# A change to a kernel

A Trainium2 kernel in raw Bass. Each change is traced through the code before it is run; then its result is given, and at the end why.

## The inputs

From the reference program:

~~~python
D_MODEL = 1024
BATCH = 1
SEQ = 256
DEPTH = 1
N_META = 16
LEAD = 128
N_PAD = LEAD - N_META
M_HEADS = 4
M_HEAD_DIM = D_MODEL // M_HEADS
M_INNER = M_HEADS * M_HEAD_DIM
CONV_W = 4
CHUNK = 64
F_BIAS_LO = 3.0
F_BIAS_HI = 6.0
A_HEADS = 8
A_HEAD_DIM = D_MODEL // (2 * A_HEADS)
A_VDIM = 2 * A_HEAD_DIM
A_INNER = A_HEADS * A_VDIM
Q_BLOCK = 128
N_EXPERTS = 16
N_GROUPS = 4
EXPERTS_PER_GROUP = N_EXPERTS // N_GROUPS
TOP_K = 2
D_EXPERT = D_MODEL
DN_ALPHA = (2 * DEPTH) ** 0.25
DN_BETA = (8 * DEPTH) ** -0.25
LN_EPS = 1e-5
NEG = -1e30
SPLITS = (M_INNER, M_INNER, M_HEADS, M_HEADS, A_INNER, A_INNER, A_INNER, D_MODEL, D_MODEL)
D_IN = 7176
kernel_name = 'hybrid_mlstm_diffattn_groupmoe_block'
~~~

The reference program's inputs, by name, type and shape:

~~~text
x: float32 [1, 256, 1024]
meta_tokens: float32 [16, 1024]
ln_in_g: float32 [1024]
ln_in_b: float32 [1024]
w_in: float32 [1, 1024, 7176]
conv_w: float32 [1, 4, 1024]
conv_b: float32 [1, 1024]
wq_m: float32 [1, 4, 256, 256]
wk_m: float32 [1, 4, 256, 256]
wv_m: float32 [1, 4, 256, 256]
b_i: float32 [1, 4]
b_f: float32 [1, 4]
m_norm_g: float32 [1, 1024]
lam_q1: float32 [1, 64]
lam_k1: float32 [1, 64]
lam_q2: float32 [1, 64]
lam_k2: float32 [1, 64]
a_norm_g: float32 [1, 128]
w_branch_m: float32 [1, 1024, 1024]
w_branch_a: float32 [1, 1024, 1024]
w_out: float32 [1, 1024, 1024]
ln1_g: float32 [1, 1024]
ln1_b: float32 [1, 1024]
ln2_g: float32 [1, 1024]
ln2_b: float32 [1, 1024]
w_router: float32 [1024, 16]
router_bias: float32 [16]
w_gate_e: float32 [1, 16, 1024, 1024]
w_up_e: float32 [1, 16, 1024, 1024]
w_down_e: float32 [1, 16, 1024, 1024]
~~~

## The kernel

This version passes the check below. Parts that the changes do not touch are left out, as marked.

~~~python
import math
from contextlib import ExitStack
import concourse.bass as bass
from concourse import mybir
F32 = mybir.dt.float32
F32R = mybir.dt.float32r
I32 = mybir.dt.int32
BF16 = mybir.dt.bfloat16
ALU = mybir.AluOpType
ACT = mybir.ActivationFunctionType
AX = mybir.AxisListType
P = 128
D = 1024
KB = D // P
META = 16
T = 256
S = META + T
# ... lines 18 to 20 left out
AH, AD, AV = 8, 64, 128
# ... lines 22 to 32 left out
XM, OG, KA, QA, VA, GA, GB, WM, WA = range(9)
COLUMN = {XM: 0, OG: 1024, QA: 2056, KA: 3080, VA: 4104, GA: 5128, GB: 6152}
MATRICES = [XM, OG, "heads", KA, QA, VA, GA, GB, WM, WA, "out"]
PIECES = 2 * KB
NBUF = 4
# ... lines 38 to 56 left out
def build(ctx, nc, x, meta, ln_in_g, ln_in_b, w_in, conv_w, conv_b, wq, wk, wv, b_i, b_f, m_norm_g,
# ... lines 58 to 90 left out
    minus_half = perm("minus_half", [P, 2 * AH])
# ... lines 92 to 94 left out
    chan = perm("chan", [P, 81])
# ... lines 96 to 117 left out
    rinv = perm("rinv", [P, 2, TT, 2])
    ssq, vea, rstda = (nc.alloc_sbuf_tensor_at(n, [P, TT * AH], F32, offset=stats8_at + 64 * i)
                       for i, n in enumerate(("ssq", "vea", "rstda")))
    AHEAD = 144 + S
    ahead_w = nc.alloc_sbuf_tensor_at("ahead_w", [P, AHEAD], BF16, offset=mrow_at)
# ... lines 123 to 130 stand in the diff
    rows_in = at("rows_in", [P, 2, D], F + 12288)
    HB = 4
    hfull = at("hfull", [P, HB, S], F + 55616)
    nmr0 = at("nmr0", [P, 1], F + 59968)
    lamv = at("lamv", [P, 4, AD], F + 23168)
    lamp = at("lamp", [P, 2, AD], F + 24192)
# ... lines 137 to 139 left out
    qm = at("qm", [P, KB, T], F)
# ... lines 141 to 147 left out
    before = at("before", [P, P], F + 39072)
# ... lines 149 to 154 left out
    wgt = at("wgt", [P, 2, 3, T], F + 29248)
# ... lines 156 to 159 left out
    qa = at("qa", [P, KB, T], F + 12288)
    sg = at("sg", [P, KB, T], F + 20480)
    vat = at("vat", [P, KB, S], F + 28672)
    oall = at("oall", [P, TT, D], F + 28672)
    att2 = at("att2", [P, P], F + 37376)
    ka = at("ka", [P, KB, S], F + 38720)
# ... lines 166 to 175 stand in the diff
    mg_hi = at("mg_hi", [P, KB, T], 0, F32R)
    mg_lo = at("mg_lo", [P, KB, T], 8192, F32R)
    h1 = at("h1", [P, TT, D], 17408)
    down_y = (at("down_y0", [P, 2, D], F + 8192), at("down_y1", [P, 2, D], F + 24576))
    ht = at("ht", [P, KB, T], F)
# ... lines 181 to 184 left out
    logit_parts = at("logit_parts", [P, T], F + 2048)
# ... lines 186 to 218 left out
    ps = nc.alloc_psum_tensor("ps", [P, 8, 512], F32)
    turned1 = ps[:, 0:4, :].rearrange("p a (b c) -> p (a b) c", c=T)
# ... lines 221 to 245 left out
    s.h_odd = nc.alloc_semaphore("h_odd")
    s.x1_ready = nc.alloc_semaphore("x1_ready")
    s.h_hi = nc.alloc_semaphore("h_hi")
    s.h_lo = nc.alloc_semaphore("h_lo")
    s.wif_split = nc.alloc_semaphore("wif_split")
    s.if_done = nc.alloc_semaphore("if_done")
# ... lines 252 to 257 stand in the diff
    s.hp_done = nc.alloc_semaphore("hp_done")
    s.hp_act = nc.alloc_semaphore("hp_act")
    s.conv_first = nc.alloc_semaphore("conv_first")
    s.gates_ready = nc.alloc_semaphore("gates_ready")
# ... lines 262 to 289 left out
    s.o_copied = nc.alloc_semaphore("o_copied")
# ... lines 291 to 293 left out
    s.ya_ready = nc.alloc_semaphore("ya_ready")
    s.ym_t = nc.alloc_semaphore("ym_t")
    s.ym_hi_s = nc.alloc_semaphore("ym_hi_s")
    s.ym_lo_s = nc.alloc_semaphore("ym_lo_s")
# ... lines 298 to 305 stand in the diff
    s.resid_done = nc.alloc_semaphore("resid_done")
    s.var1 = nc.alloc_semaphore("var1")
    s.rstd1 = nc.alloc_semaphore("rstd1")
    s.h1_ready = nc.alloc_semaphore("h1_ready")
# ... lines 310 to 345 left out
    evac = [nc.alloc_semaphore(f"evac_{n}") for n in range(9)]
# ... lines 347 to 352 left out
    META_ROWS = slice(32, 32 + META)
# ... lines 354 to 369 left out
    def piece(section, blk, kh):
        a = slot_of(section)
        return raw[:, a, 4 * kh:4 * kh + 4, bass.ds(blk * P, P)]
    def half_row(section, n):
        half, k = divmod(n, KB)
        if section == "out" and half:
            quarter, pair = divmod(k, 4)
            c0 = 512 + 256 * quarter
            return raw[:, slot_of(section), 2 * pair:2 * pair + 2, c0:c0 + 256]
        return raw[:, slot_of(section), k, 512 * half:512 * half + 512]
    def ring_row(buf, section, n):
        if section == "out" and n >= KB:
            return buf[:, n % NBUF, :].rearrange("p (a c) -> p a c", c=256)
        return buf[:, n % NBUF, :]
    OUT_PART = ((0, 512), (512, 256), (768, 256))
    def out_bank(part, t):
        return ps[:, 4 + 2 * t + part % 2, 0:OUT_PART[part][1]]
    FIRST_PIECE = {OG: PIECES * OG, "out": OUT_BASE}
# ... lines 388 to 393 stand in the diff
    @block.sync
    def _(sp):
        dram = {WM: w_bm[0], WA: w_ba[0], "out": w_out[0]}
        free = {KA: ("lo", 1), QA: ("lo", 2), VA: ("heads", 0), GA: ("lo", 3), GB: ("lo", 4),
                WM: ("lo", 5), WA: ("lo", 6), "out": ("lo", 7)}
        for j in range(3):
            src = meta if j == 0 else x[0, P * (j - 1):P * j, :]
            sp.dma_start(xt[0:src.shape[0], j, :], src).then_inc((s.x_in0, s.x_in1, s.x_in2)[j], 16)
        sp.wait_ge(s.x_in1, 16)
        for m, what in enumerate(MATRICES):
# ... lines 404 to 418 left out
            if what == "heads":
# ... lines 420 to 422 left out
                continue
            if what in free:
                kind, done = free[what]
                if kind == "lo":
                    sp.wait_ge(s.lo_ready, PIECES * done)
                else:
                    sp.wait_ge(s.hp_done, HEAD_GROUPS)
            for q in range(4):
                if what == XM:
# ... lines 432 to 434 left out
                    continue
                if what in dram:
                    src = rows_of(dram[what], q)
                else:
                    src = rows_of(w_in[0, :, COLUMN[what]:COLUMN[what] + D], q)
                sp.dma_start(raw_quarter(m % 3, q), src).then_inc(raw_in[m % 3][q], 16)
        sp.dma_start(flat(down_x[:]), flat(four_rows(w_down[0, 1], 0))).then_inc(down_x_in, 16)
        for j, (w, done) in enumerate(((w_gate, 8), (w_up, 9), (w_down, 10))):
# ... lines 443 to 448 left out
            sp.wait_ge(s.lo_ready, PIECES * done)
# ... lines 450 to 452 left out
            if j == 0:
                sp.wait_ge(evac[WM], KB + 2)
                sp.dma_start(flat(up_x_right[1][:]), flat(four_rows(w_up[0, 1], 1)[:, 2:4, :])).then_inc(up_x_in[2], 16)
                sp.dma_start(flat(down_y[0][:]), flat(four_rows(w_down[0, 1], 1)[:, 0:2, :])).then_inc(down_y_in[0], 16)
        sp.wait_ge(s.pieces_used, OUT_BASE + PIECES + NBUF)
# ... lines 458 to 541 left out
    def _(pool):
# ... lines 543 to 579 left out
        pool.sem_inc(s.xc_ready, 2)
# ... lines 581 to 598 left out
        pool.tensor_copy(ahead_w[:, META:META + P], ahead_b[:]).then_inc(s.masks_ready, 1)
# ... lines 600 to 617 left out
    def _(act):
# ... lines 619 to 624 left out
        for narrow, wide in ((ident_b, ident), (late_b, late), (ahead_b, ahead), (before_b, before)):
            act.copy(narrow[:], wide[:]).then_inc(s.masks_ready, 1)
        act.wait_ge(s.nmr_ready, 1)
        act.activation(xt[:, 1, :], xt[:, 1, :], ACT.Identity, bias=nmr0[:], scale=rstd[:, 1:2]).then_inc(s.x1_ready, 1)
        def split(section, blk, odd):
            for kh in range(2):
                if section == XM:
                    act.wait_ge(raw_in[0][blk // 2], 16)
                elif isinstance(blk, int) and blk == 0:
                    for q in (2 * kh, 2 * kh + 1):
                        act.wait_ge(raw_in[slot_of(section)][q], 16 * lap_of(section))
                act.wait_ge(s.pieces_used, blk * 2 + (PIECES * section + kh + 1))
# ... lines 637 to 659 stand in the diff
                    split(section, blk + 1, (blk + 1) % 2)
                    evacuate(section, blk, blk % 2)
                    if extra:
                        extra(blk, blk % 2)
            else:
                with act.Fori(0, KB // 2 - 1) as i:
                    for j in range(2):
                        split(section, i * 2 + (j + 1), (j + 1) % 2)
                        evacuate(section, i * 2 + j, j)
                        if extra:
                            extra(i * 2 + j, j)
            split(section, KB - 1, 1)
            evacuate(section, KB - 2, 0)
            if extra:
                extra(KB - 2, 0)
            if following in (OG, "out"):
                split_half_row(following, 0)
                split_half_row(following, 1)
            elif following is not None:
                split(following, 0, 0)
            evacuate(section, KB - 1, 1)
            if extra:
                extra(KB - 1, 1)
        def split_half_row(section, n):
            if n < KB and n % 2 == 0:
                act.wait_ge(raw_in[slot_of(section)][n // 2], 16 * lap_of(section))
            act.wait_ge(s.pieces_used, FIRST_PIECE[section] + n + 1)
            act.copy(ring_row(whi, section, n), half_row(section, n)).then_inc(s.hi_ready, 1)
        def conv_first(blk, odd):
            act.wait_ge(evac[XM], blk + 3)
            act.activation(xc[:, blk, :], xm[:, blk, 0:S], ACT.Identity, bias=chan[:, C_CONVB + blk:C_CONVB + blk + 1],
                           scale=c_conv(0, blk)).then_inc(s.conv_first, 1)
        def conv_sigmoid(behind, odd):
# ... lines 693 to 697 left out
            act.activation(csig[:, odd, :], xc[:, bass.ds(blk, 1), :], ACT.Sigmoid).then_inc(s.conv_sig, 1)
        split(XM, 0, 0)
        def full_half(k):
# ... lines 701 to 703 left out
            act.activation(hfull[:, k % HB, :], ps[:, 4 + k % 4, 0:S], ACT.Identity, bias=chan[:, C_LNB + k:C_LNB + k + 1],
                           scale=chan[:, C_LNG + k:C_LNG + k + 1]).then_inc(s.h_odd, 1)
        def high_half(k):
            act.wait_ge(s.h_odd if k % 2 else s.h_even, k // 2 + 1)
            act.copy(hi_h[:, k, :], hfull[:, k % HB, :]).then_inc(s.h_hi, 1)
# ... lines 709 to 715 left out
        def output_gate(half):
            act.wait_ge(s.pieces_used, PIECES * OG + KB * (half + 1) + NBUF)
            for t in range(TT):
                act.activation(ot[:, t, 512 * half:512 * half + 512], ps[:, OG_BANK[half][t], :], ACT.Sigmoid
                               ).then_inc(evac[OG], 1)
        act.wait_ge(s.hres_ready, TT)
        for blk in range(KB):
# ... lines 723 to 725 left out
            if blk == 0:
                act.wait_ge(s.gates_in, 48)
                act.copy(wif_parts[:, :, 0:MH], wif[:, :, MH:2 * MH]).then_inc(s.wif_split, 1)
                act.copy(wif_parts[:, :, 32:32 + MH], wif[:, :, 0:MH]).then_inc(s.wif_split, 1)
# ... lines 730 to 738 left out
        for g in range(16):
# ... lines 740 to 744 left out
            if g % 2 == 0:
                act.copy(qm[:, g // 2, :], ps[:, 4 + g % 4, 0:T]).then_inc(s.hp_act, 1)
            else:
                act.mul(km[:, g // 2, :], ps[:, 4 + g % 4, 0:S], MD ** -0.5).then_inc(s.hp_act, 1)
            if g == 3:
                act.wait_ge(s.scan_e, 1)
                act.activation(scan[:, 1, SCAN:], gtmp[:, 1, :], ACT.Exp, scale=-1.0).then_inc(s.act, 1)
# ... lines 752 to 758 left out
        for v in range(8):
# ... lines 760 to 767 left out
            act.copy(vm[:, st, h, 0:MD], ps[:, 4 + v % 4, 0:MD]).then_inc(s.hp_act, 1)
# ... lines 769 to 779 left out
        def keep_values(g):
# ... lines 781 to 784 left out
            act.copy(va[rows, st, 512 * half:512 * half + 512], ps[0:n, VA_BANK[g], :]).then_inc(s.va_ready, 1)
# ... lines 786 to 789 left out
        stream(VA, GA, left_values)
        def softmax_exp(h):
# ... lines 792 to 795 left out
            for t, (c0, n) in ((1, (144, S)), (0, (0, 144))):
                for half in range(2):
                    last = act.activation(ea[:, h % 2, half, c0:c0 + n], ps[:, 4 + 2 * (h % 2) + half, c0:c0 + n],
# ... lines 799 to 801 left out
        def squares(h):
            act.wait_ge(s.o_copied, h + 1)
            for t in range(TT):
                if h + t:
                    act.wait_ge(s.o_squared, TT * h + t)
                act.activation(junk[:], oall[:, t, P * h:P * h + P], ACT.Square,
                               accum_out=ssq[:, t * AH + h:t * AH + h + 1]).then_inc(s.o_squared, 1)
# ... lines 809 to 812 left out
        split(GA, 1, 1)
        softmax_exp(1)
        for h in range(AH):
# ... lines 816 to 818 left out
            act.copy(att[:], ps[:, 0, 0:3 * P]).then_inc(s.at_act, 1)
            if h + 2 < KB:
                split(GA, h + 2, h % 2)
            elif h + 2 == KB:
                split(GB, 0, 0)
            evacuate(GA, h, h % 2)
            if h + 2 < AH:
                softmax_exp(h + 2)
# ... lines 827 to 844 stand in the diff
                act.wait_ge(s.merged_s, blk + 3)
                act.copy(mg_hi[:, blk, :], merged[:, blk, :]).then_inc(s.mg_hi_s, 1)
        stream(WA, "out", merged_hi)
        merged_hi(KB, 0)
        for n in range(2, PIECES):
            split_half_row("out", n)
        act.activation(table_load[:], neglam[0:1, :], ACT.Exp)
        for b in range(4):
            act.wait_ge(s.ht_t1, b + 1)
            act.copy(ht[:, 2 * b:2 * b + 2, :], turned1[:, 2 * b:2 * b + 2, :]).then_inc(s.ht_ready, 1)
        act.wait_ge(s.ht_t1, 5)
        act.copy(logit_parts[:], ps[:, 0, 0:T]).then_inc(s.ht_ready, 1)
# ... lines 857 to 861 left out
        for t in range(TT):
            act.activation(h1[:, t, :], h1[:, t, :], ACT.Identity, bias=nmr[:, t:t + 1],
                           scale=rstd[:, t:t + 1]).then_inc(s.h1_ready, 1)
        act.wait_ge(s.gath_done, 1)
        act.copy(xsb[:], ps[:, B_GATH, :]).then_inc(s.xsb_ready, 1)
        act.wait_ge(s.units_ready, 1)
        count = act.value_load(total[:], min_val=NE, max_val=UNITS - 2)
        with act.Fori(0, count) as u:
            act.wait_ge(s.gate_used, u * 4 + 4)
            act.activation(hs[:], ps[:, B_GATE, :], ACT.Sigmoid).then_inc(s.gsig_ready, 1)
            act.wait_ge(s.gath_done, u + 2)
            act.copy(xsb[:], ps[:, B_GATH, :]).then_inc(s.xsb_ready, 1)
            act.wait_ge(s.ht_done, u + 1)
            act.copy(hid[:], ps[:, B_HT, :].rearrange("p (a c s) -> p a c s", c=2, s=SLOTS)).then_inc(s.hid_ready, 1)
            act.wait_ge(s.down_used, u * 4 + 4)
            act.wait_ge(s.wpt_ready, u * 2 + 3)
            act.activation(z_hi[:], ps[:, B_Z, :], ACT.Identity, scale=slot_weight[:]).then_inc(s.z_ready, 1)
# ... lines 879 to 882 left out
        act.mul(tail_sums[:, 1:2], tail_sums[:, 0:1], -1.0 / D).then_inc(s.tail_sum, 1)
# ... lines 884 to 887 left out
    def _(dve):
# ... lines 889 to 899 left out
        def tile_norm(j):
            n = rows[j]
            dve.tensor_scalar(xt[0:n, j, :], xt[0:n, j, :], mv[0:n, j, 0:1], rstd[0:n, j:j + 1],
                              ALU.subtract, ALU.mult).then_inc(s.xn_ready, 1)
# ... lines 904 to 922 left out
        dve.tensor_copy(chan[:], ps[:, 3, 0:81]).then_inc(s.chan_ready, 1)
# ... lines 924 to 926 left out
        own(dve.tensor_scalar(chan[:, C_AG:C_AG + 1], chan[:, C_AG:C_AG + 1], 1.0 - LAM_INIT, None, ALU.mult))
        def full_half(k):
            dve.wait_ge(s.ht_t, k + 1)
            dve.tensor_scalar(hfull[:, k % HB, :], ps[:, 4 + k % 4, 0:S], chan[:, C_LNG + k:C_LNG + k + 1],
                              chan[:, C_LNB + k:C_LNB + k + 1], ALU.mult, ALU.add).then_inc(s.h_even, 1)
        def low_half(k):
            dve.wait_ge(s.h_hi, k + 1)
            dve.tensor_tensor(lo_h[:, k, :], hfull[:, k % HB, :], hi_h[:, k, :].bitcast(F32),
                              ALU.subtract).then_inc(s.h_lo, 1)
        def split(section, blk, odd):
            for kh in range(2):
                b = 2 * odd + kh
                dve.wait_ge(s.hi_ready, blk * 2 + (PIECES * section + kh + 1))
                dve.tensor_tensor(wlo[:, b, :].rearrange("p (k c) -> p k c", c=P), piece(section, blk, kh),
# ... lines 941 to 992 stand in the diff
            elif following is not None:
                split(following, 0, 0)
            close(KB - 1, 1)
        def split_half_row(section, n):
            dve.wait_ge(s.hi_ready, FIRST_PIECE[section] + n + 1)
            dve.tensor_tensor(ring_row(wlo, section, n), half_row(section, n), ring_row(whi, section, n).bitcast(F32),
                              ALU.subtract).then_inc(s.lo_ready, 1)
        def conv(last_blk, odd):
# ... lines 1001 to 1004 left out
            for w in range(1, CONV):
                for b, blk in enumerate(pair):
                    if w > 1:
                        dve.wait_ge(s.dve, own.n - 1 + (w == CONV - 1 and b == 1))
                    ins = dve.scalar_tensor_tensor(out=xc[:, bass.ds(blk, 1), :], in0=xm[:, bass.ds(blk, 1), w:w + S],
                                                   scalar=c_conv(w, blk), in1=xc[:, bass.ds(blk, 1), :],
# ... lines 1011 to 1039 left out
        dve.wait_ge(evac[XM], KB + 2)
        for blk in range(KB):
# ... lines 1042 to 1044 left out
            if blk == 0:
# ... lines 1046 to 1050 left out
                dve.sem_inc(s.wif_split, 1)
# ... lines 1052 to 1076 left out
        dve.tensor_copy(qm[:, 2, :], ps[:, 4, 0:T]).then_inc(s.hp_act, 1)
# ... lines 1078 to 1083 left out
        def prefix(src, dst, op):
            step = 1
            while step < S:
# ... lines 1087 to 1089 left out
                src, dst, step = dst, src, 2 * step
# ... lines 1091 to 1100 left out
        dve.scalar_tensor_tensor(out=gtmp[:, 1, :], in0=scan[:, b_at, SCAN:], scalar=-1.0, in1=mrow[:],
                                 op0=ALU.mult, op1=ALU.subtract).then_inc(s.gates_ready, 1)
# ... lines 1103 to 1115 left out
        dve.tensor_copy(at_col[META_ROWS, 2, :], ps[0:META, B_AUX, 8:12]).then_inc(s.aux_ready, 1)
# ... lines 1117 to 1146 left out
        dve.wait_ge(evac[OG], 2 * TT)
# ... lines 1148 to 1159 left out
        def head_norm(blk, odd):
            dve.wait_ge(s.rstd8_ready, 1)
            h1_ = hh8[:, bass.ds(blk, 1), :].rearrange("p a b -> p (a b)")
            dve.tensor_scalar(h1_, h1_, mv8[:, bass.ds(blk, 1), 0], rstd8[:, bass.ds(blk, 1)],
                              ALU.subtract, ALU.mult).then_inc(s.hn_ready, 1)
        stream(KA, QA, head_stats, per=1)
# ... lines 1166 to 1185 left out
        def row_max(h):
            dve.wait_ge(s.s_done, h + 1)
            b = 4 + 2 * (h % 2)
            for t, (c0, n) in enumerate(((0, 144), (144, S))):
                last = dve.tensor_reduce(nmax[:, h % 2, t, :], ps[:, b:b + 2, c0:c0 + n], AX.X, ALU.max, negate=True)
            last.then_inc(s.nmax_done, 1)
        def combine(h):
# ... lines 1193 to 1199 left out
            for t, (c0, n) in enumerate(((0, 144), (144, S))):
                ins = dve.scalar_tensor_tensor(out=ea[:, e, 0, c0:c0 + n], in0=ea[:, e, 1, c0:c0 + n],
                                               scalar=rinv[:, e, t, 1:2], in1=ea[:, e, 0, c0:c0 + n],
# ... lines 1203 to 1207 left out
        def take_output(h):
            dve.wait_ge(s.av_done, h + 1)
            for t in range(TT):
                ins = dve.tensor_scalar(oall[:, t, P * h:P * h + P], ps[:, t, 3 * P:4 * P],
                                        rinv[:, h % 2, t, 0:1], None, ALU.mult)
                if t:
                    ins.then_inc(s.o_copied, 1)
# ... lines 1215 to 1219 left out
        split(GA, 1, 1)
        for h in range(AH):
            dve.wait_ge(s.tr_done, h + 1)
            dve.tensor_copy(att2[0:META, :], ps[0:META, 1, 0:P]).then_inc(s.at_dve, 1)
            dve.tensor_copy(att2[META_ROWS, :], ps[0:META, 1, P:2 * P]).then_inc(s.at_dve, 1)
            if h + 1 < AH:
                combine(h + 1)
            if h + 2 < AH:
                row_max(h + 2)
            if h + 2 < KB:
# ... lines 1230 to 1235 stand in the diff
            some = slice(n0, n0 + n)
# ... lines 1237 to 1258 stand in the diff
                dve.tensor_scalar(vea[:], ssq[:], 1.0 / AV, EPS, ALU.mult, ALU.add).then_inc(s.vara, 1)
                dve.wait_ge(s.o_copied, AH)
# ... lines 1261 to 1277 stand in the diff
        def residual_part(t, part):
            c0, n = OUT_PART[part]
            dve.scalar_tensor_tensor(out=h1[:, t, c0:c0 + n], in0=hres[:, t, c0:c0 + n], scalar=ALPHA, in1=out_bank(part, t),
                                     op0=ALU.mult, op1=ALU.add).then_inc(s.resid_done, 1)
        def stats_part(t, part):
            c0, n = OUT_PART[part]
            dve.wait_ge(s.resid_done, TT * part + t + 1)
            for q in range(c0 // 256, (c0 + n) // 256):
                own(dve.bn_stats(stats8[:, 4 * t + q, :], h1[:, t, 256 * q:256 * q + 256]))
        dve.wait_ge(s.hres_ready, TT)
        for n in range(2, PIECES):
            split_half_row("out", n)
            if n == KB + NBUF - 1:
                dve.wait_ge(s.pieces_used, OUT_BASE + KB + NBUF)
                residual_part(0, 0)
            elif n == KB + NBUF:
                residual_part(1, 0)
            elif n in (KB + NBUF + 1, KB + NBUF + 2):
                stats_part(n - (KB + NBUF + 1), 0)
        for part, used in ((1, 12), (2, PIECES)):
            dve.wait_ge(s.pieces_used, OUT_BASE + used + NBUF)
# ... lines 1299 to 1319 left out
        def load_unit(u):
            return (dve.value_load(unit_of[0:1, 0, bass.ds(u, 1)], min_val=0, max_val=NE - 1),
                    dve.value_load(unit_of[0:1, 1, bass.ds(u, 1)], min_val=0, max_val=MAXBLK - 1))
        def pick_tokens(e, b):
            for t in range(TT):
                dve.tensor_scalar(pick[:, t, :], slotno[:].rearrange("p a b -> p (a b)"), boff[:, bass.ds(b, 1)],
                                  slot[:, t, bass.ds(e, 1)], ALU.add, ALU.is_equal).then_inc(s.pick_ready, 1)
# ... lines 1327 to 1409 left out
        src = 0
        for step in (1, 2, 4, 8):
# ... lines 1412 to 1414 left out
            src = 1 - src
# ... lines 1416 to 1420 left out
        dve.tensor_copy(blocks[:, 1, :], ends_f[:, 1 - src, 32:]).then_inc(s.units_ready, 1)
# ... lines 1422 to 1451 left out
        e1, b1 = load_unit(1)
# ... lines 1453 to 1463 left out
        with dve.Fori(0, count) as u:
# ... lines 1465 to 1482 left out
            dve.scalar_tensor_tensor(out=z_lo[:], in0=ps[:, B_Z, :], scalar=slot_weight[:], in1=z_hi[:].bitcast(F32),
                                     op0=ALU.mult, op1=ALU.subtract).then_inc(s.acc_base, 1)
        variance(0)
        dve.wait_ge(s.rows_in_in, 64)
        for t in range(TT):
            if t:
                dve.wait_ge(s.tail_sum, 2)
            for c in range(2):
                cols = slice(512 * c, 512 * c + 512)
                own(dve.scalar_tensor_tensor(out=raw[:, ESLOT[0], t, cols], in0=tail_x[:, cols] if t else ps[:, B_ACC[c], :],
                                             scalar=tail_sums[:, 1:2] if t else mv[:, t, 0:1], in1=rows1[:, 0, cols],
                                             op0=ALU.add if t else ALU.subtract, op1=ALU.mult))
# ... lines 1495 to 1501 left out
    def _(pe):
        mm = pe.matmul
        pe.sem_inc(s.pieces_used, NBUF)
        def keep_warm(bank_no, n):
            for _ in range(n):
                mm(ps[:, bank_no, 0:P], ident[:], ident[:], start=True, stop=True)
        def warm_up(n):
            for _ in range(n):
                mm(ps[:, 2, 0:S], mparts[:, 0:P], mparts[:], start=True, stop=True)
# ... lines 1511 to 1518 left out
        for k in range(KB):
# ... lines 1520 to 1522 left out
            c = slice(P * k, P * k + P)
            b = 4 + k % 4
            pe.transpose(ps[:, b, 0:META], xt[0:META, 0, c], ident[0:META, 0:META])
            pe.transpose(ps[:, b, META:META + P], xt[:, 1, c], ident[:])
# ... lines 1527 to 1538 stand in the diff
            last.then_inc(s.pieces_used, 1)
        def stream(section, hi, lo, c0, before_sem, blocks=KB, start=0):
            n = width(section, c0)
            if before_sem is not None:
                pe.wait_ge(*before_sem)
            if start == 0:
# ... lines 1545 to 1551 stand in the diff
                        products(o, 2 * j + kh, hi, lo, c0, n, kh)
        def stream_piece(section, hi, lo, c0, blk, kh, by_k=False):
            n = width(section, c0)
# ... lines 1555 to 1561 stand in the diff
                stream_piece(XM, hi_h, lo_h, 0, blk, kh, blk == 0)
        stream(XM, hi_h, lo_h, 0, None, KB, 2)
        for n in range(PIECES):
            half, k = divmod(n, KB)
            if n == KB:
                pe.wait_ge(evac[XM], KB + 2)
            pe.wait_ge(s.lo_ready, PIECES * OG + n + 1)
            for t in range(TT):
                o = ps[:, OG_BANK[half][t], :]
                c = slice(META + P * t, META + P * t + P)
                mm(o, hi_h[:, k, c], whi[:, n % NBUF, :], start=(k == 0), stop=False)
                mm(o, lo_h[:, k, c], whi[:, n % NBUF, :], start=False, stop=False)
                last = mm(o, hi_h[:, k, c], wlo[:, n % NBUF, :], start=False, stop=(k == KB - 1))
            last.then_inc(s.pieces_used, 1)
        pe.wait_ge(s.wif_split, 3)
        pe.wait_ge(evac[OG], 1)
        for k in range(KB):
            mm(ps[:, 2, 0:S], wif_parts[:, k, :], hi_h[:, k, :], start=(k == 0), stop=False)
            last = mm(ps[:, 2, 0:S], wif_parts[:, k, :], lo_h[:, k, :], start=False, stop=(k == KB - 1))
# ... lines 1581 to 1583 left out
        def gate_columns():
# ... lines 1585 to 1587 left out
            for t in range(TT):
                last = pe.transpose(ps[:, B_AUX, 12 + MH * t:12 + MH * t + MH], gtmp[:, 1, META + P * t:META + P * t + P],
                                    ident[0:MH, 0:MH])
            last.then_inc(s.gates_t, 1)
        for g in range(16):
# ... lines 1593 to 1597 left out
            for c in range(2):
                w = hw[:, 8 * (g % 2) + 2 * h + c, P * eb:P * eb + P]
                c0 = META if g % 2 == 0 else 0
                last = mm(ps[:, 4 + g % 4, 0:S - c0], w, xc[:, 2 * h + c, c0:S], start=(c == 0), stop=(c == 1))
            last.then_inc(s.hp_done, 1)
        pe.wait_ge(evac[OG], 2 * TT)
# ... lines 1604 to 1619 left out
        def scores(h):
# ... lines 1621 to 1629 left out
            for st, (c0, t0, rows, m0, mn) in enumerate(((0, 0, P, META, 112), (256, 112, P, 0, P),
                                                         (400, 240, META, 0, META))):
                to = META_ROWS if st == 2 else slice(0, P)
                mm(ps[to, b, c0:c0 + T - t0], part_sel[0:64 + MH, h:h + 1].to_broadcast([64 + MH, rows]),
                   mparts[0:64 + MH, META + t0:S], start=True, stop=False, skip_group_check=True)
                last = mm(ps[to, b, c0:c0 + mn], ident_b[0:rows, 0:rows], late_b[0:rows, m0:m0 + mn], start=False,
                          stop=True, skip_group_check=True)
# ... lines 1637 to 1642 left out
            for st, (c0, t0, rows) in enumerate(((0, 0, P), (256, 112, P), (400, 240, META))):
                to = META_ROWS if st == 2 else slice(0, P)
                for c in range(2):
                    last = mm(ps[to, b, c0:c0 + T - t0], km[:, 2 * h + c, STILES[st][0]:STILES[st][0] + rows],
                              qm[:, 2 * h + c, t0:T], start=(c == 0), stop=(c == 1))
            last.then_inc(s.sc_done, 1)
        def numerators(h):
            pe.wait_ge(s.w_done, h + 1)
            if h == 0:
                pe.wait_ge(evac[OG], 2 * TT)
# ... lines 1653 to 1656 left out
            few = slice(0, META)
            for t, st, rows, opens, closes in ((0, 0, slice(0, P), True, False), (1, 0, slice(0, P), True, False),
                                               (1, 1, slice(0, P), False, False), (0, 1, few, False, True),
                                               (1, 2, META_ROWS, False, True)):
                last = mm(ps[:, 2 * (h % 2) + t, 0:MD + 1], wgt[rows, h % 2, st, P * t:P * t + P],
                          vm[rows, st, h, :], start=opens, stop=closes)
            last.then_inc(s.num_done, 1)
        scores(0)
        for h in range(MH):
            if h + 1 < MH:
                scores(h + 1)
# ... lines 1668 to 1674 stand in the diff
        stream(VA, hi_h, lo_h, 0, (evac[KA], KB + 2), KB - 2)
        def turn_values(g):
            st, half = g % 3, g // 3
            s0, n = STILES[st]
# ... lines 1679 to 1681 left out
        def attend(h):
# ... lines 1683 to 1685 left out
            for half in range(2):
                mm(ps[:, b + half, 0:AHEAD], ident_b[:], ahead_w[:], start=True, stop=False, skip_group_check=True)
            for t, (c0, n) in enumerate(((0, 144), (144, S))):
                for half in range(2):
                    r = slice(AD * half, AD * half + AD)
                    last = mm(ps[:, b + half, c0:c0 + n], qa[r, h, P * t:P * t + P], ka[r, h, 0:n], start=False,
                              stop=True, skip_group_check=True)
            last.then_inc(s.s_done, 1)
        for kh in range(2):
            stream_piece(VA, hi_h, lo_h, 0, KB - 2, kh)
        pe.wait_ge(evac[VA], 4 + 2)
        for g in range(3):
            turn_values(g)
        for kh in range(2):
            stream_piece(VA, hi_h, lo_h, 0, KB - 1, kh)
        pe.wait_ge(evac[QA], KB + 2)
# ... lines 1702 to 1704 left out
        attend(0)
        attend(1)
        pe.wait_ge(evac[VA], KB + 2)
        for g in range(3, 6):
# ... lines 1709 to 1715 stand in the diff
                for t in range(TT):
                    c = T * (k % 2) + P * t
                    last = pe.transpose(ps[:, 4 + k // 2, c:c + P], src[:, t, P * k:P * k + P], ident[:])
            last.then_inc(turned, 1)
        for h in range(AH):
            e = h % 2
            pe.wait_ge(s.attn_done, h + 1)
            if h >= 1:
                pe.wait_ge(s.at_act, h)
                pe.wait_ge(s.at_dve, 2 * h)
                pe.wait_ge(s.o_copied, h)
            pe.transpose(ps[:, 0, 0:P], ea[:, e, 0, 0:P], ident[:])
            pe.transpose(ps[:, 0, P:2 * P], ea[:, e, 0, 144:144 + P], ident[:])
            pe.transpose(ps[:, 0, 2 * P:3 * P], ea[:, e, 0, 144 + P:144 + 2 * P], ident[:])
            pe.transpose(ps[0:META, 1, 0:P], ea[:, e, 0, P:P + META], ident[:])
            pe.transpose(ps[0:META, 1, P:2 * P], ea[:, e, 0, 144 + 2 * P:144 + S], ident[:]).then_inc(s.tr_done, 1)
# ... lines 1732 to 1738 stand in the diff
                turn(hh, s.ym_t, range(4))
            pe.wait_ge(s.at_act, h + 1)
            pe.wait_ge(s.at_dve, 2 * h + 2)
            c = slice(P * h, P * h + P)
            o1, o2 = ps[:, 0, 3 * P:4 * P], ps[:, 1, 3 * P:4 * P]
            mm(o1, att[:, 0:P], va[:, 0, c], start=True, stop=False, skip_group_check=True)
            mm(o2, att[:, P:2 * P], va[:, 0, c], start=True, stop=False, skip_group_check=True)
            mm(o2, att[:, 2 * P:3 * P], va[:, 1, c], start=False, stop=False, skip_group_check=True)
            mm(o1, att2[0:META, :], va[0:META, 1, c], start=False, stop=True, skip_group_check=True)
# ... lines 1748 to 1764 stand in the diff
                pe.wait_ge(s.resid_done, TT * part + t + 1)
                for k in range(c0 // P, (c0 + n) // P):
                    last = pe.transpose(turned1[:, k, P * t:P * t + P], h1[:, t, P * k:P * k + P], ident[:])
                    if t == TT - 1 and k % 2:
                        last.then_inc(s.ht_t1, 1)
        def logits(half):
            pe.wait_ge(s.ht_ready, 2 * half + 2)
            for g in range(4):
                k = 4 * half + g
                both = k - g // 3
                last = mm(ps[32 * g:32 * g + 32, 0, 0:T], wr[:, both:both + 2, :].rearrange("p a e -> p (a e)"), ht[:, k, :],
                          start=(half == 0), stop=(half == 1))
            return last
        for n in range(PIECES):
# ... lines 1779 to 1788 left out
            for i, k in enumerate(ks):
                w1, w2 = (w[:, n % NBUF, width_n * i:width_n * i + width_n] for w in (whi, wlo))
                for t in range(TT):
                    o = out_bank(part, t)
                    c = slice(P * t, P * t + P)
                    mm(o, mg_hi[:, k, c], w1, start=(k == 0), stop=False)
                    mm(o, mg_lo[:, k, c], w1, start=False, stop=False)
                    last = mm(o, mg_hi[:, k, c], w2, start=False, stop=(k == KB - 1))
            last.then_inc(s.pieces_used, 1)
            if n == PIECES - 2:
                pe.wait_ge(evac[WM], KB + 2)
                pe.wait_ge(evac[WA], KB + 2)
                turn_part(0)
        def clear(bank_no, alone):
            mm(ps[:, bank_no, :].rearrange("p (r c) -> p r c", c=P), zero_b[:].to_broadcast([P, P]),
               before_b[:].unsqueeze(1).to_broadcast([P, 4, P]), start=True, stop=alone, skip_group_check=True)
# ... lines 1805 to 1831 left out
        mm(ps[:, 0, 2 * NE:3 * NE], ones_b, mask_b[:, 1, :], start=False, stop=True, **g).then_inc(s.rank_done, 1)
        def scatter(z_no, last=False):
# ... lines 1834 to 1851 left out
        def turn_rows(bank_no, rows, turned):
            for a in range(4):
                last = pe.transpose(ps[:, bank_no, P * a:P * a + P], every_fourth(rows, a), ident[:])
            last.then_inc(turned, 1)
# ... lines 1856 to 1917 left out
        def expert(e, odd, loaded=None):
# ... lines 1919 to 1954 left out
~~~

## The check

Each version is built for the chip and then run in the instruction-level simulator with its race detector on. The run must end, and the outputs must be finite and agree with the reference within bounds. A version can fail by a data race, a semaphore race, a deadlock, NaN or inf, wrong values, a read of memory that it has not written, or a refusal by the build. The simulator fills memory that was never written with NaN and refuses most reads of bytes that still belong to an earlier tile.

## Change 1, to the kernel above

~~~diff
--- before.py
+++ after.py
@@ -123,8 +123,8 @@
     work = (top[0] + 63) // 64 * 64
     def at(name, shape, offset, dt=F32):
         return nc.alloc_sbuf_tensor_at(name, shape, dt, offset=work + offset)
-    hi_h = at("hi_h", [P, KB, S], 0, F32R)
-    lo_h = at("lo_h", [P, KB, S], 8704, F32R)
+    h_parts = at("h_parts", [P, 2, KB, S], 0, F32R)
+    hi_h, lo_h = h_parts[:, 0], h_parts[:, 1]
     hres = at("hres", [P, TT, D], 17408)
     F = 25600
     xt = at("xt", [P, 3, D], F)
@@ -166,10 +166,10 @@
     ea = at("ea", [P, 2, 2, 416], F + 47424)
     att = at("att", [P, 3 * P], F + 54080)
     junk = at("junk", [P, P], F + 36864)
-    ym_hi = at("ym_hi", [P, KB, T], F, F32R)
-    ym_lo = at("ym_lo", [P, KB, T], F + 8192, F32R)
-    ya_hi = at("ya_hi", [P, KB, T], F + 36864, F32R)
-    ya_lo = at("ya_lo", [P, KB, T], F + 45056, F32R)
+    ym_parts = at("ym_parts", [P, 2, KB, T], F, F32R)
+    ya_parts = at("ya_parts", [P, 2, KB, T], F + 36864, F32R)
+    ym_hi, ym_lo = ym_parts[:, 0], ym_parts[:, 1]
+    ya_hi, ya_lo = ya_parts[:, 0], ya_parts[:, 1]
     sg2 = at("sg2", [P, KB, T], F + 55616)
     merged = at("merged", [P, KB, T], F + 28672)
     mtmp = at("mtmp", [P, 2, T], F + 53248)
@@ -252,6 +252,9 @@
     s.hi_ready = nc.alloc_semaphore("hi_ready")
     s.lo_ready = nc.alloc_semaphore("lo_ready")
     s.pieces_used = nc.alloc_semaphore("pieces_used")
+    s.half_out = nc.alloc_semaphore("half_out")
+    s.halves_added = nc.alloc_semaphore("halves_added")
+    s.sg2_ready = nc.alloc_semaphore("sg2_ready")
     s.conv_acc = nc.alloc_semaphore("conv_acc")
     s.conv_sig = nc.alloc_semaphore("conv_sig")
     s.xc_ready = nc.alloc_semaphore("xc_ready")
@@ -298,8 +301,6 @@
     s.ya_t = nc.alloc_semaphore("ya_t")
     s.ya_hi_s = nc.alloc_semaphore("ya_hi_s")
     s.ya_lo_s = nc.alloc_semaphore("ya_lo_s")
-    s.ym_full = nc.alloc_semaphore("ym_full")
-    s.ya_full = nc.alloc_semaphore("ya_full")
     s.merged_s = nc.alloc_semaphore("merged_s")
     s.mg_hi_s = nc.alloc_semaphore("mg_hi_s")
     s.mg_lo_s = nc.alloc_semaphore("mg_lo_s")
@@ -388,6 +389,7 @@
     OG_BANK = ((2, 3), (0, 1))
     def bank(section, blk_odd):
         return 2 * (section % 2) + blk_odd
+    HALVED = (QA, GA, GB, WM, WA)
     def c_conv(w, blk):
         return chan[:, bass.ds(w * KB + blk, 1)]
     C_CONVB, C_LNG, C_LNB, C_MG, C_AG, C_L1G, C_L1B = 32, 40, 48, 56, 64, 65, 73
@@ -637,23 +639,26 @@
                 b = 2 * odd + kh
                 act.copy(whi[:, b, :].rearrange("p (k c) -> p k c", c=P), piece(section, blk, kh)).then_inc(s.hi_ready, 1)
         def evacuate(section, blk, odd):
-            if section in (WM, WA):
-                return
             act.wait_ge(s.pieces_used, blk * 2 + (PIECES * section + 2 + NBUF))
             src = ps[:, bank(section, odd), :]
             b1 = bass.ds(blk, 1)
+            if section in (WM, WA):
+                if section == WA:
+                    act.wait_ge(s.merged_s, blk + 1)
+                act.copy(mtmp[:, odd:odd + 1, :], src[:, 0:T].unsqueeze(1)).then_inc(s.half_out, 1)
+                return
             if section == XM:
                 act.copy(xm[:, b1, CONV - 1:], src[:, 0:S].unsqueeze(1)).then_inc(evac[XM], 1)
             elif section == KA:
                 act.copy(ka[:, b1, :], src[:, 0:S].unsqueeze(1)).then_inc(evac[KA], 1)
             elif section == QA:
-                act.mul(qa[:, b1, :], src[:, 0:T].unsqueeze(1), AD ** -0.5).then_inc(evac[QA], 1)
+                act.mul(qa[:, b1, :], src[:, 0:T].unsqueeze(1), AD ** -0.5).then_inc(s.half_out, 1)
             elif section == VA:
                 act.copy(vat[:, b1, :], src[:, 0:S].unsqueeze(1)).then_inc(evac[VA], 1)
             elif section == GA:
-                act.copy(sg[:, b1, :], src[:, 0:T].unsqueeze(1)).then_inc(evac[GA], 1)
+                act.copy(sg[:, b1, :], src[:, 0:T].unsqueeze(1)).then_inc(s.half_out, 1)
             else:
-                act.activation(sg2[:, b1, :], src[:, 0:T].unsqueeze(1), ACT.Sigmoid).then_inc(evac[GB], 1)
+                act.copy(sg2[:, b1, :], src[:, 0:T].unsqueeze(1)).then_inc(s.half_out, 1)
         def stream(section, following, extra=None):
             if section in (XM, GB, WA):
                 for blk in range(KB - 2):
@@ -827,18 +832,22 @@
             if h:
                 squares(h - 1)
         squares(AH - 1)
-        def branch_hi(full, hi_sem, hi):
-            def step(blk, odd):
-                act.wait_ge(full, blk + 1)
-                act.copy(hi[:, bass.ds(blk, 1), :], mtmp[:, odd:odd + 1, :]).then_inc(hi_sem, 1)
-            return step
-        ym_step = branch_hi(s.ym_full, s.ym_hi_s, ym_hi)
+        turned = ps[:, 4:8, :].rearrange("p a (b c) -> p (a b) c", c=T)
+        def ym_step(blk, odd):
+            act.wait_ge(s.ym_t, 2)
+            act.mul(ym_hi[:, blk:blk + 1, :], turned[:, blk:blk + 1, :], chan[:, C_MG + blk:C_MG + blk + 1]).then_inc(s.ym_hi_s, 1)
+        def ya_and_gate(blk, odd):
+            act.wait_ge(s.ya_t, 1)
+            b1 = bass.ds(blk, 1)
+            act.mul(ya_hi[:, b1, :], turned[:, b1, :], chan[:, C_AG:C_AG + 1]).then_inc(s.ya_hi_s, 1)
+            act.wait_ge(evac[GB], blk + 3)
+            act.activation(sg2[:, b1, :], sg2[:, b1, :], ACT.Sigmoid).then_inc(s.sg2_ready, 1)
         def gate_and_hi(blk, odd):
             ym_step(blk, odd)
             act.wait_ge(evac[GA], blk + 3)
             act.activation(sg[:, blk, :], sg[:, blk, :], ACT.Sigmoid).then_inc(s.sg_ready, 1)
         stream(GB, WM, gate_and_hi)
-        stream(WM, WA, branch_hi(s.ya_full, s.ya_hi_s, ya_hi))
+        stream(WM, WA, ya_and_gate)
         def merged_hi(ahead, odd):
             blk = ahead - 1
             if blk >= 0:
@@ -941,52 +950,52 @@
                                   whi[:, b, :].bitcast(F32).rearrange("p (k c) -> p k c", c=P),
                                   ALU.subtract).then_inc(s.lo_ready, 1)
         def evacuate(section, blk, odd):
-            if section not in (WM, WA):
+            if section not in HALVED:
                 return
-            dve.wait_ge(s.pieces_used, blk * 2 + (PIECES * section + 2 + NBUF))
-            src = ps[:, bank(section, odd), 0:T].unsqueeze(1)
+            dve.wait_ge(s.half_out, blk + (KB * HALVED.index(section) + 1))
+            src = ps[:, bank(section, odd), T:2 * T].unsqueeze(1)
             b1 = bass.ds(blk, 1)
-            if section == WM:
+            half = mtmp[:, odd:odd + 1, :]
+            if section == QA:
+                dve.scalar_tensor_tensor(out=qa[:, b1, :], in0=src, scalar=AD ** -0.5, in1=qa[:, b1, :], op0=ALU.mult,
+                                         op1=ALU.add).then_inc(evac[QA], 1)
+            elif section == GA:
+                dve.tensor_tensor(sg[:, b1, :], src, sg[:, b1, :], ALU.add).then_inc(evac[GA], 1)
+            elif section == GB:
+                dve.tensor_tensor(sg2[:, b1, :], src, sg2[:, b1, :], ALU.add).then_inc(evac[GB], 1)
+            elif section == WM:
+                dve.tensor_tensor(half, src, half, ALU.add).then_inc(s.halves_added, 1)
                 dve.wait_ge(s.sg_ready, blk + 1)
-                dve.tensor_tensor(merged[:, b1, :], src, sg[:, b1, :], ALU.mult).then_inc(evac[WM], 1)
+                dve.wait_ge(s.halves_added, blk + 1)
+                dve.tensor_tensor(merged[:, b1, :], half, sg[:, b1, :], ALU.mult).then_inc(evac[WM], 1)
             else:
-                dve.wait_ge(s.merged_s, blk + 1)
-                dve.tensor_tensor(mtmp[:, odd:odd + 1, :], src, sg2[:, b1, :], ALU.mult).then_inc(evac[WA], 1)
+                dve.tensor_tensor(half, src, half, ALU.add).then_inc(evac[WA], 1)
+                dve.wait_ge(s.sg2_ready, blk + 1)
                 dve.wait_ge(evac[WA], blk + 3)
-                dve.tensor_tensor(merged[:, b1, :], mtmp[:, odd:odd + 1, :], merged[:, b1, :],
-                                  ALU.add).then_inc(s.merged_s, 1)
-        def stream(section, following, extra=None, per=0, ahead_of=None):
+                dve.tensor_tensor(half, half, sg2[:, b1, :], ALU.mult).then_inc(s.halves_added, 1)
+                dve.wait_ge(s.halves_added, blk + (KB + 1))
+                dve.tensor_tensor(merged[:, b1, :], half, merged[:, b1, :], ALU.add).then_inc(s.merged_s, 1)
+        def stream(section, following, extra=None, per=0):
             n0 = own.n
             def close(blk, odd):
-                if section == WA:
-                    evacuate(section, blk, odd)
+                evacuate(section, blk, odd)
                 if extra:
                     extra(blk, odd)
-                if section != WA:
-                    evacuate(section, blk, odd)
             if section in (XM, GB, WA):
                 for blk in range(KB - 2):
-                    if ahead_of:
-                        ahead_of(blk, blk % 2)
                     split(section, blk + 1, (blk + 1) % 2)
                     close(blk, blk % 2)
             else:
                 with dve.Fori(0, KB // 2 - 1) as i:
                     own.base = i * (2 * per)
                     for j in range(2):
-                        if ahead_of:
-                            ahead_of(i * 2 + j, j)
                         split(section, i * 2 + (j + 1), (j + 1) % 2)
                         close(i * 2 + j, j)
                 assert own.n == n0 + 2 * per
                 own.base = 0
                 own.n = n0 + (KB - 2) * per
-            if ahead_of:
-                ahead_of(KB - 2, 0)
             split(section, KB - 1, 1)
             close(KB - 2, 0)
-            if ahead_of:
-                ahead_of(KB - 1, 1)
             if following in (OG, "out"):
                 split_half_row(following, 0)
                 split_half_row(following, 1)
@@ -1230,6 +1239,7 @@
                 split(GA, h + 2, h % 2)
             elif h + 2 == KB:
                 split(GB, 0, 0)
+            evacuate(GA, h, h % 2)
             take_output(h)
         o4 = oall[:].rearrange("p t (h v) -> p (t h) v", v=AV)
         def output_norm(n0, n):
@@ -1237,22 +1247,15 @@
             dve.wait_ge(s.rstda_ready, 1)
             dve.tensor_tensor(o4[:, some, :], o4[:, some, :], rstda[:, some].unsqueeze(2).to_broadcast([P, n, AV]),
                               ALU.mult).then_inc(s.ya_ready, 1)
-        def branch(full, hi_sem, lo_sem, hi, lo, gain):
-            def scale(blk, odd):
-                dve.wait_ge(lo_sem, blk + 1)
-                dve.tensor_scalar(mtmp[:, odd:odd + 1, :], turned[:, bass.ds(blk, 1), :], gain(blk), None,
-                                  ALU.mult).then_inc(full, 1)
+        turned = ps[:, 4:8, :].rearrange("p a (b c) -> p (a b) c", c=T)
+        def branch(hi_sem, lo_sem, hi, lo, gain):
             def low(blk, odd):
                 dve.wait_ge(hi_sem, blk + 1)
                 b1 = bass.ds(blk, 1)
-                dve.tensor_tensor(lo[:, b1, :], mtmp[:, odd:odd + 1, :], hi[:, b1, :].bitcast(F32),
-                                  ALU.subtract).then_inc(lo_sem, 1)
-            dve.sem_inc(lo_sem, 2)
-            return scale, low
-        turned = ps[:, 4:8, :].rearrange("p a (b c) -> p (a b) c", c=T)
-        dve.wait_ge(s.ym_t, 2)
-        scale, low = branch(s.ym_full, s.ym_hi_s, s.ym_lo_s, ym_hi, ym_lo,
-                            lambda blk: chan[:, bass.ds(blk + C_MG, 1)])
+                dve.scalar_tensor_tensor(out=lo[:, b1, :], in0=turned[:, b1, :], scalar=gain(blk), in1=hi[:, b1, :].bitcast(F32),
+                                         op0=ALU.mult, op1=ALU.subtract).then_inc(lo_sem, 1)
+            return low
+        low = branch(s.ym_hi_s, s.ym_lo_s, ym_hi, ym_lo, lambda blk: chan[:, bass.ds(blk + C_MG, 1)])
         def norm_and_low(blk, odd):
             if blk == 0:
                 dve.wait_ge(s.o_squared, TT * AH)
@@ -1261,17 +1264,15 @@
             else:
                 output_norm(0 if blk == 1 else 2 * blk, 4 if blk == 1 else 2)
             low(blk, odd)
-        stream(GB, WM, norm_and_low, ahead_of=scale)
-        dve.wait_ge(s.ya_t, 1)
-        scale, low = branch(s.ya_full, s.ya_hi_s, s.ya_lo_s, ya_hi, ya_lo, lambda blk: chan[:, C_AG:C_AG + 1])
-        stream(WM, WA, low, ahead_of=scale)
+        stream(GB, WM, norm_and_low)
+        stream(WM, WA, branch(s.ya_hi_s, s.ya_lo_s, ya_hi, ya_lo, lambda blk: chan[:, C_AG:C_AG + 1]))
         def merged_lo(ahead, odd):
             blk = ahead - 1
             if blk >= 0:
                 dve.wait_ge(s.mg_hi_s, blk + 1)
                 dve.tensor_tensor(mg_lo[:, blk, :], merged[:, blk, :], mg_hi[:, blk, :].bitcast(F32),
                                   ALU.subtract).then_inc(s.mg_lo_s, 1)
-        dve.wait_ge(s.ya_lo_s, KB + 2)
+        dve.wait_ge(evac[WM], KB + 2)
         dve.sem_inc(s.merged_s, 2)
         stream(WA, "out", merged_lo)
         merged_lo(KB, 0)
@@ -1527,12 +1528,23 @@
             pe.transpose(ps[:, b, META + P:S], xt[:, 2, c], ident[:]).then_inc(s.ht_t, 1)
         def width(section, c0):
             return S - c0 if section not in (WM, WA) else T
+        def out_of(section, blk_odd, n):
+            return ps[:, bank(section, blk_odd), 0:2 * T if n == T else n]
         def products(o, b, hi, lo, c0, n, kh, by_k=False):
             for kk in range(4):
                 k = 4 * kh + kk
                 if by_k:
                     pe.wait_ge(s.h_lo, k + 1)
                 w1, w2 = whi[:, b, P * kk:P * kk + P], wlo[:, b, P * kk:P * kk + P]
+                if n == T:
+                    both, high = hi[:, :, k, c0:c0 + n], hi[:, 0, k, c0:c0 + n]
+                    if k == KB - 1:
+                        mm(o[:, 0:T], w2, high, start=False, stop=False, skip_group_check=True)
+                    last = mm(o.rearrange("p (a c) -> p a c", c=T), w1, both, start=(k == 0), stop=(k == KB - 1),
+                              skip_group_check=True)
+                    if k < KB - 1:
+                        mm(o[:, 0:T], w2, high, start=False, stop=False, skip_group_check=True)
+                    continue
                 mm(o, w1, hi[:, k, c0:c0 + n], start=(k == 0), stop=False)
                 mm(o, w1, lo[:, k, c0:c0 + n], start=False, stop=False)
                 last = mm(o, w2, hi[:, k, c0:c0 + n], start=False, stop=(k == KB - 1))
@@ -1545,7 +1557,7 @@
                 pe.sem_inc(evac[section], 2)
             with pe.Fori(start // 2, blocks // 2) as i:
                 for j in range(2):
-                    o = ps[:, bank(section, j), 0:n]
+                    o = out_of(section, j, n)
                     pe.wait_ge(evac[section], i * 2 + (j + 1))
                     for kh in range(2):
                         pe.wait_ge(s.lo_ready, i * 4 + (PIECES * section + 2 * j + kh + 1))
@@ -1555,7 +1567,7 @@
             if kh == 0:
                 pe.wait_ge(evac[section], blk + 1)
             pe.wait_ge(s.lo_ready, PIECES * section + 2 * blk + kh + 1)
-            products(ps[:, bank(section, blk % 2), 0:n], 2 * (blk % 2) + kh, hi, lo, c0, n, kh, by_k)
+            products(out_of(section, blk % 2, n), 2 * (blk % 2) + kh, hi, lo, c0, n, kh, by_k)
         pe.sem_inc(evac[XM], 2)
         for blk in range(2):
             for kh in range(2):
@@ -1668,7 +1680,7 @@
             numerators(h)
         stream(KA, hi_h, lo_h, 0, (s.hh_done, TT * (MH - 1)))
         pe.wait_ge(s.hh_done, TT * MH)
-        stream(QA, hi_h, lo_h, META, None)
+        stream(QA, h_parts, None, META, None)
         pe.wait_ge(s.rout_in, 1)
         mm(ps[:, 7, 0:2 * NE], one[:].to_broadcast([P, P]), rout_sum[:].rearrange("p a e -> p (a e)"), start=True,
            stop=True).then_inc(s.rout_done, 1)
@@ -1709,7 +1721,7 @@
             turn_values(g)
         pe.sem_inc(evac[GA], 2)
         for kh in range(2):
-            stream_piece(GA, hi_h, lo_h, META, 0, kh)
+            stream_piece(GA, h_parts, None, META, 0, kh)
         pe.wait_ge(s.va_ready, 6)
         def turn(src, turned, ks=range(KB)):
             for k in ks:
@@ -1732,7 +1744,7 @@
             if h + 2 < AH:
                 attend(h + 2)
             if h + 1 < KB:
-                stream_piece(GA, hi_h, lo_h, META, h + 1, 0)
+                stream_piece(GA, h_parts, None, META, h + 1, 0)
             else:
                 pe.wait_ge(s.exp_done, 2 * AH)
                 pe.wait_ge(s.hn_ready, TT * MH)
@@ -1748,17 +1760,16 @@
             mm(o2, att2[META_ROWS, :], va[META_ROWS, 2, c], start=False, stop=True,
                skip_group_check=True).then_inc(s.av_done, 1)
             if h + 1 < KB:
-                stream_piece(GA, hi_h, lo_h, META, h + 1, 1)
+                stream_piece(GA, h_parts, None, META, h + 1, 1)
             else:
                 turn(hh, s.ym_t, range(4, KB))
-        stream(GB, hi_h, lo_h, META, (s.o_copied, AH))
-        pe.wait_ge(s.ym_full, KB)
+        stream(GB, h_parts, None, META, (s.o_copied, AH))
+        pe.wait_ge(s.ym_lo_s, KB)
         pe.wait_ge(s.ya_ready, KB - 1)
         turn(oall, s.ya_t)
-        pe.wait_ge(s.ym_lo_s, KB + 2)
-        stream(WM, ym_hi, ym_lo, 0, (evac[GA], KB + 2))
-        pe.wait_ge(s.ya_lo_s, KB + 2)
-        stream(WA, ya_hi, ya_lo, 0, (evac[GB], KB + 2))
+        stream(WM, ym_parts, None, 0, (evac[GA], KB + 2))
+        pe.wait_ge(s.ya_lo_s, KB)
+        stream(WA, ya_parts, None, 0, (evac[GB], KB + 2))
         def turn_part(part):
             c0, n = OUT_PART[part]
             for t in range(TT):
~~~

### Trace

1. Hunks in order.
- `h_parts` [P,2,KB,S] replaces `hi_h`/`lo_h`; `ym_parts`, `ya_parts` likewise.
- New semaphores `half_out`, `halves_added`, `sg2_ready`; `ym_full`, `ya_full` removed.
- `HALVED = (QA, GA, GB, WM, WA)`.
- ACT `evacuate`: copies columns 0:T of the bank, increments `half_out`; WM/WA go to `mtmp`.
- ACT `ym_step`, `ya_and_gate`: `ym_hi`/`ya_hi` straight from `turned` (banks 4 to 7); late sigmoid of `sg2`.
- DVE `evacuate`: adds columns T:2T, increments `evac`; `close` evacuates first; `ahead_of` gone.
- DVE attention loop gains `evacuate(GA, ...)`.
- DVE `branch`: `low` reads `turned`; seed of 2 on `lo_sem` gone; wait before the `merged_s` seed becomes `evac[WM] >= 10`.
- PE: n == T outputs span 512 columns; `products` rewritten; waits on `ym_lo_s`, `ya_lo_s` become KB.

2. Layout. 8·272·4 = 8704, the old `lo_h` offset; 8·256·4 = 8192, the old `ym_lo` offset, and 36864+8192 = 45056, the old `ya_lo` offset. Same bytes, same writers under the names `hi_h`, `lo_h` and so on.

3. PE `products`, n == T. Moving operand `both` is [128,2,256] = 512 columns; output is 512 fp32, one bank. `mm` at k == 0 has `start=True` over all 512 columns, so the later `w2` matmul adds into 0:T. Sum of the halves: w1·hi + w2·hi + w1·lo, the old three terms. Sections with n = S = 272 (XM, KA, VA) keep the old path. Banks: `bank` = 2·(section%2)+odd: QA(3), GA(5), WM(7) use 2,3; GB(6), WA(8) use 0,1.

4. Which instruction carries `pieces_used`? The function ends in `last.then_inc(s.pieces_used, 1)`, after the `kk` loop (`continue` only skips the old matmuls).
- kh = 1, kk = 3: k = 7, the `w2` matmul comes first, `last` is the final one. Matmuls start and complete in program order, as the Trainium skill, PSUM — Partial Sum Buffer, states, so the increment covers all of the piece.
- kh = 0, kk = 3: k = 3 < KB−1, so `last` is the `w1` matmul and `mm(o[:, 0:T], w2, high, ...)` follows it. That matmul reads `wlo[:, b, 384:512]` with b = 2·odd, and `hi`. The increment for the kh = 0 piece fires before that read is complete.

5. Who rewrites `wlo[:, b]`? DVE `split`: waits `hi_ready >= blk*2 + PIECES*section + kh + 1` only. ACT `split` waits `pieces_used >= blk*2 + PIECES*section + kh + 1`, seeded with NBUF = 4, so piece n waits for piece n−4 only. On that chain alone the write of `wlo[b]` for (blk+2, kh 0) is ordered only after `last` of (blk, kh 0). Does queue order on ACT add more?
- QA stream, i = 0: j = 0 `split(1)`, `evacuate(0)`; j = 1 `split(2)`. `evacuate(0)` waits `pieces_used >= 0 + 48 + 2 + 4 = 54`: pieces 48 and 49 done, so the k = 7 `last` of block 0, which follows the trailing matmul. `split(2)` comes after that wait. Middle: `split(4)` follows `evacuate(2)` (58). Tail: `split(7)` follows `evacuate(5)`; `split(following,0,0)` follows `evacuate(6)`. The following section's `split(1)` follows `evacuate(7)`. Closed for QA, GB, WM, WA; WM and WA now have this wait because the early `return` moved below it.
- WA to "out": `split_half_row(0)`, `(1)` use ring slots 0,1 of block 6, after `evacuate(6)`; n = 2,3 come after `evacuate(7)`. Closed by those waits.
- GA in the attention loop: trip h runs `split(GA, h+2)` before `evacuate(GA, h)`. It starts with `act.copy(att[:], ...)`; the waits before it (816 to 818) are left out. PE prints `tr_done` of head h after `stream_piece(GA, h, 1)` of trip h−1 (block 0 before the loop), and `att` reads those transposes, so it needs `tr_done >= h+1`. That lies behind block h's trailing matmul. h = 6: `split(GB,0,0)` reuses slots 0,1 of block 6, issued in trip 5. h = 7 none. GB `split(1)` follows `evacuate(GA,7)`. DVE's own `dve.wait_ge(s.tr_done, h + 1)` precedes its `split(GA, h+2)` in print, and DVE is the writer of `wlo`: that line closes it.

6. `half_out` counts: QA 1..8, GA 9..16, GB 17..24, WM 25..32, WA 33..40; DVE waits blk + 8·index + 1. One incrementer, ACT. DVE reads the bank's upper half only after ACT's read of the lower half; PE reuses the bank at `evac >= blk+1` (seed 2), now incremented by DVE after its read. For WM, `evac[WM]` sits on the multiply, which waits `halves_added >= blk+1` for the add. `halves_added`: WM 1..8, WA 9..16, matching `blk + 9`.

7. `mtmp` reuse, ACT write against DVE reads.
- WM blk ≥ 2: ACT waits `pieces_used` for block blk, which PE ran after `evac[WM] >= blk+1`, the multiply of blk−2 that last read `half`. Ordered.
- WA blk 0,1: `merged_s >= 1,2` met by the seed, sent after `evac[WM] >= 10`. WA blk ≥ 2: `merged_s >= blk+1` is the final add of blk−2. Can the seed and real increments meet one wait? The seed comes first on DVE; values 1,2 seed, 3.. real. Ordered.
- `mtmp` F+53248..55296 starts where `ya_lo` ends (45056+8192 = 53248) and overlays `att` (F+54080) and `ea`, both finished before WM, behind `o_copied` and ACT order.

8. `turned`. ACT `ym_step` waits `ym_t >= 2`; DVE `low` waits `ym_hi_s >= blk+1`. Blocks 2a and 2a+1 share bank 4+a. Can ACT read block 1 while DVE reads block 0 in bank 4? The same PSUM page warns that two engines on one bank × quadrant collide, reads included. ACT order in GB: `ym_step(0)`, `split(2)`, `evacuate(1)`, `ym_step(1)`. `evacuate(1)` waits for PE block 1, which needs DVE `split(1)` and `evac[GB] >= 2` (seed). DVE order: `split(1)`, `evacuate(0)`, `norm_and_low(0)` ending in `low(0)`. PE block 1 depends on nothing after `split(1)`; ACT `split(2)` waits only on `pieces_used`; `gate_and_hi(0)` waits `evac[GA] >= 3`, long met. So `low(0)` on DVE (bank 4, columns 0:256) and `ym_step(1)` on ACT (bank 4, columns 256:512), all 128 partitions, have no semaphore between them. At blk 0 `low(0)` is also held behind `o_squared` and the `vea` op. Pair (2,3): `ym_step(3)` follows `evacuate(3)`, PE block 3 needs DVE `split(3)`, which precedes `close(2)`, and `evac[GB] >= 4` (block 1). `low(2)` is again unordered, bank 5. Before the change only DVE read `turned`.

9. WM stream, `ya_and_gate`: after `act.mul` of block 0 ACT waits `evac[GB]`, met; block 1's `act.mul` follows `evacuate(WM,1)`, needing DVE `split(1)` only. `low(0)` against `ya_hi` block 1 in bank 4: same gap.

10. Remaining. PE overwrites banks 4 to 7 after `ym_lo_s >= 8`, covering ACT's reads through `ym_hi_s`. `stream(WA)` waits `ya_lo_s >= 8`; eight increments without seed. Each new DVE op has at most one PSUM tensor input. `evac[QA] >= 10` guards `qa`; `sg_ready`, `sg2_ready` guard the sigmoids. No wait cycle appears: `ya_and_gate` and `gate_and_hi` wait on finished sections.

11. Weighing. Counts, values and ring reuse close. The unordered ScalarE and VectorE reads of one PSUM bank (step 8, first at bank 4 in the GB stream, again in step 9) are present in the dependency graph on every schedule. Forecast: a PSUM bank conflict reported as a data race.

Verdict before the run: it fails with a data race (chance of passing: 25 in 100).

### Result

The version failed with a data race.

~~~text
PsumBankConflict: PSUM bank conflict (core 0): Activation READ(ps) and the earlier DVE READ(ps) both use PSUM bank 4, partitions 0-31, and nothing orders them: the earlier instruction is DVE instruction #375 and engine Activation is only synchronized with DVE instructions through #372.
Prior Instruction I-2815 : DVE TensorScalarPtr wait:S[ym_hi_s]>=1 out=[dt.float32r@ym_parts_137_set+2048:[[4096, 128], [1, 256]]] in=[dt.float32@ps_set+2048:[[4096, 128], [1, 256]], dt.float32@chan_72_set+56:[[81, 128], [1, 1]], dt.float32@ym_parts_137_set:[[4096, 128], [1, 256]]] op0=AluOpType.mult reverse0=False op1=AluOpType.subtract reverse1=False apply_transpose=False is_tensor_scalar_addr=False is_scalar_tensor_tensor=True is_tensor_tensor_scan=False negate_second_output=False  update:S[ym_lo_s]++1
Current Instruction I-1608 : ACT Activation wait:S[ym_t]>=2 out=[dt.float32r@ym_parts_137_set+256:[[4096, 128], [1, 256]]] in=[dt.float32@ps_set+2304:[[4096, 128], [1, 256]], 0, dt.float32@chan_72_set+57:[[81, 128], [1, 1]], 0] func=ActivationFunctionType.Identity  update:S[ym_hi_s]++1
~~~

## Trying a fix

Step 8 found it: DVE #375, I-2815, is `low(0)` reading bank 4; Activation I-1608 is `ym_step(1)` reading it, synchronized only through #372. Step 9 names the WM twin. Each odd ACT read needs the preceding `low` count; bank order leaves even blocks free.

~~~diff
--- before.py
+++ after.py
@@ -836,7 +836,11 @@
         def ym_step(blk, odd):
             act.wait_ge(s.ym_t, 2)
+            if odd:
+                act.wait_ge(s.ym_lo_s, blk)
             act.mul(ym_hi[:, blk:blk + 1, :], turned[:, blk:blk + 1, :], chan[:, C_MG + blk:C_MG + blk + 1]).then_inc(s.ym_hi_s, 1)
         def ya_and_gate(blk, odd):
             act.wait_ge(s.ya_t, 1)
+            if odd:
+                act.wait_ge(s.ya_lo_s, blk)
             b1 = bass.ds(blk, 1)
             act.mul(ya_hi[:, b1, :], turned[:, b1, :], chan[:, C_AG:C_AG + 1]).then_inc(s.ya_hi_s, 1)
~~~

Without a seed, count `blk` is reached by `low(blk - 1)`, so both reads of a bank's even block precede ACT's odd read; `low(blk)` already waits for that. The new risk is a deadlock, but `low(blk - 1)` needs only ACT work issued earlier, and likely a Pool result for `rstda_ready`. Later WM or WA accesses, hidden until now, could still fail; the counts traced there close, so passing is likely. Chance of passing: 85 in 100.

The patched version passed the check.

The run confirms that both added waits build, end and leave no reported bank conflict; the `ya_lo_s` wait was not tested alone, and the patched version was not run on a chip. The patch cures the fault, giving up the overlap of `low` on an even block with ACT's next odd one. "needs only ACT work issued earlier" omits PE: `half_out` follows `pieces_used`. The Pool result is a guess at left-out lines.

## Why change 1 failed

Two engines may not use one PSUM bank and quadrant unordered, reads included, whichever columns they read: the message and the Trainium skill, PSUM — Partial Sum Buffer, agree on this. In the kernel before the change only DVE's `scale` read `turned`, while ACT copied from `mtmp`. That page reports the overlap on a chip as `PSUM_COLLISION`, mostly with wrong read data.

The trace in hindsight. Steps 8 and 9 decided it; the patched version closes both pairs. Step 7 holds: the seed is one increment of 2, which meets both `merged_s >= 1` and `merged_s >= 2`, and the real increments count from 3. Step 5's ACT argument through `att` rested on left-out waits; its close used the printed `dve.wait_ge(s.tr_done, h + 1)`. The patched version leaves step 4's trailing matmul untouched and passes the check, consistent with step 5.

To carry over. When a change gives a PSUM view a second reading engine, map its blocks to 2 KiB banks and check that any two accesses to one bank in the same 32-partition quadrant by two different engines, reads included, are ordered one after the other. A wait from the first reader of block n to the second does not order block n+1 in the same bank.
